# Two-layer trunk: forget-gated attention, gated convolution, squared-ReLU MLPs, gated embeddings

A Trainium2 kernel in Tile, and a series of changes to it. Each change is traced through the code, then its result is given.

The kernel takes 512 tokens of width 1024 through two layers, one with forget-gated attention and one with a gated convolution, each followed by a squared-ReLU MLP and a gated embedding. `fetch` loads weights by DMA into `raws`, `prepare` splits each into an `F32R` high part and a low rest in `pages`, and `mm3` adds three products of such pairs in a PSUM bank. Seven of the eight groups of the MLP down projection and half of the convolution projections use a seven-product scheme whose weight sums come from `add_up` or `derive`. Every tag has a fixed number of slots, waits are generated from the recorded reads and writes, and `put_off` delays a token block's transposes by a count of streamed columns. The SBUF pools take 205.7 KiB of a partition, of which the Trainium skill ("SBUF — State Buffer") states about 208 KiB as usable on trn2.

## The inputs

The reference program's inputs, by name, type and shape:

~~~text
x: float32 [1, 512, 1024]
p: float32 [2, 1, 512, 256]
norm_g: float32 [2, 6, 1024]
w_attn_in: float32 [1, 1024, 3088]
b_forget: float32 [1, 16]
w_attn_out: float32 [1, 1024, 1024]
w_conv_in: float32 [1, 1024, 3072]
conv_w: float32 [1, 3, 1024]
w_conv_out: float32 [1, 1024, 1024]
w_mlp_up: float32 [2, 1024, 4096]
w_mlp_down: float32 [2, 4096, 1024]
w_ple_proj: float32 [2, 256, 1024]
w_ple_gate: float32 [2, 1024, 1024]
~~~

## The kernel

This version passes the check below.

~~~python
from contextlib import ExitStack
import concourse.bass as bass
import concourse.tile as tile
from concourse import mybir
from concourse._compat import with_exitstack
from concourse.masks import make_identity
F32 = mybir.dt.float32
F32R = mybir.dt.float32r
AF = mybir.ActivationFunctionType
ALU = mybir.AluOpType
PSUM = bass.MemoryType.PSUM
DRAM = bass.MemoryType.DRAM
P = 128
D = 1024
S = 512
H = 16
HD = 64
FF = 4096
KT = D // P
NB = S // P
EPS = 1e-6
NEG = -1e30
PUT_OFF = 46000
LAG = 2
AHEAD = 2
PAGES = 60
SUMS = 5
RAWS = 14
LEAD = 1
V_CHUNKS = ((768, 272), (0, 512), (512, 256))
SOON = 8
O_SOON = 1
FEW = 4
BLOCKS = ((0, 0), (1, 0), (0, 1), (1, 1), (2, 1), (3, 1), (2, 0), (3, 0))
EARLY = 4
TURNED = 2
BY_HAND = 2
LEFT = 10
LATE = 0
PRODUCTS = {
    1: ("A11", "B11"), 2: ("A12", "B21"), 3: ("S4", "B22"), 4: ("A22", "T4"),
    5: ("S1", "T1"), 6: ("S2", "T2"), 7: ("S3", "T3"),
}
STEPS = (1, 2, 4, 5, 6, 7, 3)
SEVENS = "cb"
QUARTERS = ("A11", "A12", "S2", "S1", "S3", "S4", "A22")
ON_POOL = ('S3', 'S4')
class Pair:
    def __init__(self, hi, lo):
        self.hi, self.lo = hi, lo
    def at(self, view):
        return Pair(view(self.hi), view(self.lo))
@with_exitstack
def trunk(ctx: ExitStack, tc, x, pT, g, wv, wqk, bf, wo, wci, wcq, cw, wco, wup, wdn, wpp, wpg, out):
    nc = tc.nc
    pool = lambda name, bufs, **k: ctx.enter_context(tc.tile_pool(name=name, bufs=bufs, **k))
    consts = pool("consts", 1)
    raws = pool("raws", RAWS)
    normed = pool("normed", 1)
    pages = pool("pages", PAGES)
    small = pool("small", 8)
    psum = pool("psum", 8, space=PSUM)
    dram = pool("dram", 1, space=DRAM)
    sums = pool("sums", SUMS)
    def page(name, dtype=F32):
        return pages.tile([P, S], dtype, tag="pg", name=name)
    def bank(name):
        return psum.tile([P, S], F32, tag="ps", name=name)
    def stat(name, n=1, dtype=F32):
        return small.tile([P, n], dtype, tag=f"st{n}", name=name, bufs=32 if n == 1 else 8)
    ident = consts.tile([P, P], F32, tag="ident", name="ident")
    make_identity(nc, ident)
    junk = consts.tile([P, S], F32, tag="junk", name="junk")
    neg_half = consts.tile([P, 1], F32, tag="neg_half", name="neg_half")
    nc.gpsimd.memset(neg_half, -0.5)
    loads, order, where, ready, fetched, begun = [], [], {}, {}, [], [0]
    derived, recipes = {}, {}
    last_norm = []
    def plan(key, src):
        where[key] = len(order)
        order.append((key, len(loads)))
        loads.append(src)
    def plan_sums(key, forms, quarters, sums):
        at = {}
        for name, src in quarters:
            at[name] = len(loads)
            loads.append(src)
        for name in forms:
            where[(*key, *name)] = len(order)
            order.append(((*key, *name), at.get(name, key)))
        recipes[key] = at, sums
    def plan_down(l, gr):
        key = "dn", l, gr
        at = {}
        for name, r, c in (("B11", 0, 0), ("B21", 1, 0), ("B22", 1, 1)):
            for p in range(2):
                at[name, p] = len(loads)
                loads.append(wdn[l, c, 4 * gr + 2 * p + r])
        for i in STEPS:
            for p in range(2):
                name = PRODUCTS[i][1]
                where[(*key, name, p)] = len(order)
                order.append(((*key, name, p), at.get((name, p), key)))
        recipes[key] = l, gr
    def add_up(l, gr):
        block = lambda r, c: wdn[l, c, 4 * gr + r : 4 * gr + r + 3 : 2].rearrange("k p c -> p k c")
        B11, B21, B12, B22 = (block(r, c) for c in range(2) for r in range(2))
        T = {}
        for name, first, second in (("T1", B11, B12), ("T3", B12, B22),
                                    ("T2", B22, "T1"), ("T4", B21, "T2")):
            T[name] = t = sums.tile([P, 2, S], F32, tag="sum", name=f"{name}_{l}_{gr}")
            nc.sync.dma_start(t, first)
            second = T[second] if isinstance(second, str) else second
            nc.gpsimd.dma_start(t, second, accum_op=ALU.add)
        for name, t in T.items():
            for p in range(2):
                derived["dn", l, gr, name, p] = t[:, p, :]
    def plan_sevens(key, srcs):
        plan_sums(
            key,
            [(f,) for f in QUARTERS],
            [((name,), src) for name, src in zip(("A11", "A12", "A21", "A22"), srcs)],
            [
                ((name,), (a,), (b,), op)
                for name, a, b, op in (
                    ("S1", "A21", "A22", ALU.add), ("S2", "S1", "A11", ALU.subtract),
                    ("S3", "A11", "A21", ALU.subtract), ("S4", "A12", "S2", ALU.subtract),
                )
            ],
        )
    def fetch(upto):
        while len(fetched) < min(upto, len(loads)):
            n = len(fetched)
            raw = raws.tile([P, S], F32, tag="raw", name=f"raw{n}")
            fetched.append(raw)
            src = loads[n]
            nc.sync.dma_start(raw[:, : src.shape[-1]], src)
    def derive(key):
        if key[0] == "dn":
            add_up(*recipes.pop(key))
            return
        at, sums = recipes.pop(key)
        fetch(max(at.values()) + 1)
        B = {name: fetched[n][:, :S] for name, n in at.items()}
        for name, a, b, op in sums:
            t = page("_".join(str(u) for u in (*key, *name)))
            derived[(*key, *name)] = t
            B[name] = t[:, :S]
            ins = nc.gpsimd.tensor_tensor(out=B[name], in0=B[a], in1=B[b], op=op)
            if last_norm:
                tc.add_manual_dep(
                    ins.ins, last_norm.pop().ins.name,
                    mybir.DependencyInfo(mybir.DependencyClass.Sync, mybir.DependencyReason.DATA),
                )
    def prepare(upto):
        while begun[0] < min(upto, len(order)):
            n = begun[0]
            begun[0] += 1
            key, at = order[n]
            for of in (key[:3], key[:2]):
                if of in recipes:
                    derive(of)
            hi, lo = page(f"wh{n}", F32R), page(f"wl{n}", F32R)
            if isinstance(at, tuple):
                raw, w = derived.pop(key), S
                eng = nc.gpsimd if key[0] == "dn" or key[-1] in ON_POOL else nc.vector
            else:
                fetch(at + 1)
                raw, eng, w = fetched[at], nc.vector, loads[at].shape[-1]
                fetched[at] = None
            split(hi[:, :w], lo[:, :w], raw[:, :w], eng)
            ready[key] = Pair(hi[:, :w], lo[:, :w])
    def wide(*key, soon=SOON):
        prepare(where[key] + 1 + soon)
        return ready[key]
    def narrow(*key, k, c, soon=SOON):
        c += k % 2 * 256
        return wide(*key, k // 2, soon=soon).at(lambda u: u[:, c : c + P])
    for l in range(2):
        if l == 0:
            for c, (_, width) in enumerate(V_CHUNKS):
                for k in range(KT * width // 512 if width < 272 else KT):
                    plan(("v", c, k), wv[c][k])
            for i in range(KT):
                for j in range(4):
                    plan(("qk", i, j), wqk[i, j])
            for k in range(KT):
                for n in range(2):
                    plan(("o", n, k), wo[n, k])
        else:
            for s, key in enumerate((("cu", 0), ("b", 0), ("cu", 1))):
                for j in range(4):
                    plan((*key, j), wci[s, j])
            for i in range(2, KT, 2):
                for name in "ucb":
                    s = "cub".index(name)
                    if name in SEVENS:
                        plan_sevens((name, i), [wcq[i // 2 - 1, s, j] for j in range(4)])
                    else:
                        for j in range(4):
                            plan((name, i, j), wcq[i // 2 - 1, s, j])
            for n in range(2):
                for k in range(KT):
                    plan(("co", n, k), wco[n, k])
        for gr in range(8):
            for i in range(2):
                for j in range(4):
                    plan(("up", l, 2 * gr + i, j), wup[l, 2 * gr + i, j])
            if gr < 7:
                plan_down(l, gr)
                continue
            for n in range(2):
                for f in range(4):
                    plan(("dn", l, gr, n, f), wdn[l, n, 4 * gr + f])
        for k in range(2):
            plan(("p", l, k), pT[l, :, k, :])
        for n in range(2):
            for k in range(2):
                plan(("pp", l, n, k), wpp[l, n, k])
        for n in range(2):
            for k in range(KT):
                plan(("pg", l, n, k), wpg[l, n, k])
    streamed, later = [0], []
    def put_off(key, work, columns=PUT_OFF):
        later.append((streamed[0] + columns, key, work))
    def due():
        while later and later[0][0] <= streamed[0]:
            later.pop(0)[2]()
    def need(*keys):
        while any(k in keys for _, k, _ in later):
            later.pop(0)[2]()
    def mm3(ps, a, b, start, stop):
        nc.tensor.matmul(ps, a.hi, b.hi, start=start, stop=False)
        nc.tensor.matmul(ps, a.lo, b.hi, start=False, stop=False)
        nc.tensor.matmul(ps, a.hi, b.lo, start=False, stop=stop)
        streamed[0] += 3 * ps.shape[-1]
        due()
    def split(hi, lo, src, eng=nc.vector):
        nc.scalar.copy(hi, src)
        eng.tensor_tensor(out=lo, in0=src, in1=hi.bitcast(F32), op=ALU.subtract)
    def gain(l, i):
        ts = [page(f"g{l}_{i}_{n}") for n in range(2)]
        for n in range(2):
            nc.sync.dma_start(
                ts[n][:, :S],
                g[6 * l + i : 6 * l + i + 1, n * S : (n + 1) * S].partition_broadcast(P),
            )
        return ts
    def rstd(parts, name):
        v, y = stat(f"{name}_v"), stat(f"{name}_y")
        nc.gpsimd.tensor_scalar(
            out=v, in0=parts[0], scalar1=parts[1], scalar2=EPS, op0=ALU.add, op1=ALU.add
        )
        nc.gpsimd.tensor_tensor(out=y, in0=v, in1=neg_half, op=ALU.pow)
        return y
    def squares(src, name):
        ss = stat(name)
        nc.scalar.activation(junk, src, AF.Square, scale=D**-0.5, accum_out=ss)
        return ss
    def stats(t, xs, name):
        return rstd([squares(xs[n][:, :S], f"{name}_q{n}_{t}") for n in range(2)], f"{name}_r{t}")
    def scaled(t, n, xs, r, gB, name):
        h = page(f"{name}_h{t}_{n}")
        last_norm[:] = [nc.vector.scalar_tensor_tensor(
            out=h[:, :S], in0=xs[n][:, :S], scalar=r, in1=gB[n][:, :S],
            op0=ALU.mult, op1=ALU.mult,
        )]
        return h
    def turned(t, n, h, name):
        ps = bank(f"{name}_p{t}_{n}")
        for j in range(4):
            nc.tensor.transpose(ps[:, j * P : (j + 1) * P], h[:, j * P : (j + 1) * P], ident)
        return ps
    def keep(t, n, ps, hT):
        to = lambda h: h[:, 4 * n : 4 * n + 4, t * P : (t + 1) * P]
        split(to(hT.hi), to(hT.lo), ps.rearrange("p (j c) -> p j c", j=4))
    def pre_norm(t, xs, gB, hT, name, also=lambda t, n, ps: None):
        r = stats(t, xs, name)
        hs = [scaled(t, n, xs, r, gB, name) for n in range(2)]
        def turn():
            for n in range(2):
                ps = turned(t, n, hs[n], name)
                keep(t, n, ps, hT)
                also(t, n, ps)
        put_off(t, turn)
    turned_x = Pair(
        *(normed.tile([P, KT, S], F32R, tag=f"hT{s}", name=f"hT{s}") for s in "hl")
    )
    def gained(m, gB, n, name, out=None):
        mg = page(name) if out is None else out
        nc.vector.tensor_tensor(out=mg[:, :S], in0=m, in1=gB[n][:, :S], op=ALU.mult)
        return mg
    def residual(t, mg, sums, xs, name):
        r = rstd(sums, f"{name}_r{t}")
        for n in range(2):
            nc.vector.scalar_tensor_tensor(
                out=xs[n][:, :S], in0=mg[n][:, :S], scalar=r, in1=xs[n][:, :S],
                op0=ALU.mult, op1=ALU.add,
            )
    def load_x(name, t):
        xs = [page(f"{name}{t}_{n}") for n in range(2)]
        for n in range(2):
            eng = nc.scalar if name == "xa" and n else nc.sync
            eng.dma_start(xs[n][:, :S], x[t * P : (t + 1) * P, n * S : (n + 1) * S])
        return xs
    def tokens_of(pair, t):
        return pair.at(lambda h: h[:, t * P : (t + 1) * P])
    def tokens(pair, k, t):
        return pair.at(lambda h: h[:, k, t * P : (t + 1) * P])
    def soon(t, n):
        return FEW if n else SOON
    def mixer_out(kind, lhs, xs, gB, then, opened):
        mgs, sums = {}, {}
        for t, n in BLOCKS:
            if (t, n) == (2, 0):
                prepare(where[kind, 1, KT - 1] + 1 + SOON)
            at = (t, n) in opened
            ps = opened.pop((t, n)) if at else bank(f"{kind}{n}_{t}")
            for k in range(KT - 1 if at else 0, KT):
                mm3(ps, lhs(k, t), wide(kind, n, k, soon=soon(t, n)), k == 0, k == KT - 1)
            sums[t, n] = squares(ps, f"{kind}s{n}_{t}")
            mgs[t, n] = gained(ps, gB, n, f"{kind}m{n}_{t}")
            if (t, 1 - n) in mgs:
                residual(t, *([d.pop((t, i)) for i in range(2)] for d in (mgs, sums)), xs[t],
                         f"{kind}r")
                then(t)
    def attention(hT, first_x, g0, by_hand):
        b_f = consts.tile([P, H], F32, tag="bf", name="b_f")
        vs = [[page(f"v{t}_{i}", F32R) for i in range(4)] for t in range(NB)]
        n_f = NB * H
        logit = stat("logit", n_f)
        lf = Pair(stat("lf_h", n_f, F32R), stat("lf_l", n_f, F32R))
        neg_c = dram.tile([NB, H, S], F32, tag="neg_c", name="neg_c")
        def logs():
            e, u, lg = stat("f_e", n_f), stat("f_u", n_f), stat("f_l", n_f)
            neg = stat("f_n", n_f)
            nc.vector.tensor_scalar(out=neg, in0=logit, scalar1=-1.0, scalar2=None, op0=ALU.mult)
            nc.vector.tensor_tensor(out=neg, in0=logit, in1=neg, op=ALU.min)
            nc.scalar.activation(e, neg, AF.Exp)
            nc.vector.tensor_scalar(out=u, in0=e, scalar1=1.0, scalar2=None, op0=ALU.add)
            nc.scalar.activation(lg, u, AF.Ln)
            rest, ru = stat("f_r", n_f), stat("f_ru", n_f)
            nc.vector.scalar_tensor_tensor(
                out=rest, in0=u, scalar=-1.0, in1=e, op0=ALU.add, op1=ALU.subtract
            )
            nc.vector.reciprocal(ru, u)
            nc.vector.tensor_tensor(out=rest, in0=rest, in1=ru, op=ALU.mult)
            nc.vector.tensor_tensor(out=lg, in0=lg, in1=rest, op=ALU.subtract)
            logf = stat("logf", n_f)
            nc.vector.scalar_tensor_tensor(
                out=logf, in0=logit, scalar=0.0, in1=lg, op0=ALU.min, op1=ALU.subtract
            )
            split(lf.hi, lf.lo, logf)
        def sums_of_logs(tri):
            ps_c = bank("ps_c")
            for b in range(NB):
                for half in (lf.hi, lf.lo):
                    nc.tensor.matmul(
                        ps_c[:H, b * P :], half[:, b * H : (b + 1) * H], tri[:, : S - b * P],
                        start=b == 0 and half is lf.hi, stop=b == NB - 1 and half is lf.lo,
                    )
            c_T = page("c_T")
            nc.vector.tensor_copy(c_T[:H, :S], ps_c[:H, :])
            for b in range(NB):
                n = (b + 1) * P
                t = page(f"neg_c{b}")
                nc.vector.tensor_scalar(
                    out=t[:H, :n], in0=c_T[:H, :n], scalar1=c_T[:H, b * P : b * P + 1],
                    scalar2=-1.0, op0=ALU.subtract, op1=ALU.mult,
                )
                nc.sync.dma_start(neg_c[b, :, :n], t[:H, :n])
        def values(c, t, soon=SOON, between=None):
            c0, width = V_CHUNKS[c]
            n_v = min(width, D - c0)
            ps = bank(f"v{c}_{t}")
            for k in range(KT):
                if width == 256:
                    w = wide("v", c, k // 2).at(lambda u: u[:, k % 2 * 256 : k % 2 * 256 + 256])
                else:
                    w = wide("v", c, k, soon=soon)
                if k == 5 and between:
                    between()
                mm3(ps[:, :width], tokens(hT, k, t), w, k == 0, k == KT - 1)
            def keep_v():
                if n_v < width:
                    nc.vector.tensor_tensor(
                        out=logit[:, t * H : (t + 1) * H], in0=ps[:, n_v:width], in1=b_f,
                        op=ALU.add,
                    )
                for c1 in range(0, n_v, 256):
                    src = ps[:, c1 : c1 + 256].rearrange("p (i e d) -> p i e d", e=2, d=HD)
                    block = vs[t][(c0 + c1) // 256].rearrange("p (i r) -> p i r", i=2)
                    for e in range(2):
                        hi = block[:, :, 192 * e : 192 * e + HD]
                        lo = block[:, :, 64 + 64 * e : 128 + 64 * e]
                        split(hi, lo, src[:, :, e, :])
            return keep_v
        stacked, probs, outs, both = {}, {}, {}, {}
        def project(i):
            heads = [[page(f"{n}{i}_{e}", F32R) for n in ("qs", "kh", "kl")] for e in range(2)]
            stacked[i] = heads
            for s in (1, 0):
                ps = bank(f"qk{i}_{s}")
                for k in range(KT):
                    mm3(
                        ps, narrow("qk", i, k=k, c=s * P),
                        hT.at(lambda h: h[:, k, :]), k == 0, k == KT - 1,
                    )
                    if k < KT - 1:
                        yield
                for e in range(2):
                    a, b = slice(64 * e, 64 * e + 64), slice(64 - 64 * e, 128 - 64 * e)
                    q, kh, kl = heads[e]
                    if s == 0:
                        nc.scalar.mul(q[a, :S], ps[a, :], HD**-0.5)
                        nc.vector.scalar_tensor_tensor(
                            out=q[b, :S], in0=ps[a, :], scalar=HD**-0.5,
                            in1=q[a, :S].bitcast(F32), op0=ALU.mult, op1=ALU.subtract,
                        )
                    else:
                        split(kh[a, :S], kl[a, :S], ps[a, :])
                        for h in (kh, kl):
                            nc.sync.dma_start(h[b, :S].bitcast(F32), h[a, :S].bitcast(F32))
                yield
        def bias(h):
            i, e = h // 2, h % 2
            if e == 0:
                both[i] = page(f"pr{i}")
            long, rest = page(f"prl{h}"), page(f"prr{h}")
            probs[h] = [
                rest[:, 384:512], both[i][:, 256 * e : 256 * e + 256], rest[:, :384], long[:, :S],
            ]
            for b, pr in enumerate(probs[h]):
                n = (b + 1) * P
                nc.sync.dma_start(pr, neg_c[b, h : h + 1, :n].partition_broadcast(P))
                nc.gpsimd.affine_select(
                    out=pr[:, b * P : n], in_=pr[:, b * P : n], compare_op=ALU.is_ge,
                    fill=NEG, base=0, pattern=[[-1, P]], channel_multiplier=1,
                )
        def scores(h, b):
            q, kh, kl = stacked[h // 2][h % 2]
            n = (b + 1) * P
            nm = max(n, 256)
            pr = probs[h][b]
            ps = bank(f"sc{h}_{b}")
            qb = q[:, b * P : n]
            nc.tensor.matmul(ps[:, :nm], qb, kh[:, :nm], start=True, stop=False)
            nc.tensor.matmul(ps[:, :nm], qb, kl[:, :nm], start=False, stop=True)
            nmx, sm, rs = (stat(f"{s}{h}_{b}") for s in ("nmx", "sm", "rs"))
            nc.vector.tensor_tensor_reduce(
                out=pr, in0=ps[:, :n], in1=pr, scale=-1.0, scalar=3e38, op0=ALU.add,
                op1=ALU.min, accum_out=nmx,
            )
            nc.scalar.activation(pr, pr, AF.Exp, bias=nmx, scale=-1.0, accum_out=sm)
            nc.vector.reciprocal(rs, sm)
            nc.gpsimd.tensor_scalar(out=pr, in0=pr, scalar1=rs, scalar2=None, op0=ALU.mult)
        weights, mixed = {}, {}
        def turn(h, j):
            ps = bank(f"pT{h}_{j}")
            for b in range(j, NB):
                nc.tensor.transpose(
                    ps[:, b * P : (b + 1) * P], probs[h][b][:, j * P : (j + 1) * P], ident
                )
            lo_q = min(j * P, S - 256)
            ph, pl = page(f"ph{h}_{j}", F32R), page(f"pl{h}_{j}", F32R)
            if lo_q < j * P:
                for z in (ph, pl):
                    nc.gpsimd.memset(z[:, lo_q : j * P].bitcast(F32), 0.0)
            split(ph[:, j * P : S], pl[:, j * P : S], ps[:, j * P :])
            weights[h, j] = (ph, pl)
        def mix(h, j):
            e = h % 2
            if j == 0:
                mixed[h] = bank(f"ps_o{h}")
                if e == 0:
                    outs[h // 2] = page(f"oT{h // 2}")
            ps_o = mixed[h]
            lo_q = min(j * P, S - 256)
            v = vs[j][h // 4][:, h % 4 * P : (h % 4 + 1) * P]
            ph, pl = weights.pop((h, j))
            nc.tensor.matmul(ps_o[:, lo_q:], v, ph[:, lo_q:S], start=j == 0, stop=False)
            nc.tensor.matmul(ps_o[:, lo_q:], v, pl[:, lo_q:S], start=False, stop=j == NB - 1)
            if j == NB - 1:
                a, b = slice(64 * e, 64 * e + 64), slice(64 - 64 * e, 128 - 64 * e)
                o2 = page(f"o2{h}")
                nc.scalar.copy(o2[a, :S], ps_o[b, :])
                nc.vector.tensor_tensor(
                    out=outs[h // 2][a, :S], in0=ps_o[a, :], in1=o2[a, :S], op=ALU.add
                )
                if e == 1:
                    complete.append(h // 2)
                    split_o()
        banks_o = {}
        oT, complete, streaming = [], [], [True]
        def split_o():
            if streaming:
                return
            if not oT:
                oT.append(turned_x)
            while complete:
                k = complete.pop(0)
                split(oT[0].hi[:, k, :], oT[0].lo[:, k, :], outs.pop(k)[:, :S])
        def out_part(ts, ks):
            streaming.clear()
            split_o()
            for k in ks:
                for t in ts:
                    for n in range(2):
                        if (t, n) not in banks_o:
                            banks_o[t, n] = bank(f"o{n}_{t}")
                        w = wide("o", n, k, soon=O_SOON)
                        mm3(banks_o[t, n], tokens(oT[0], k, t), w, k == 0, False)
                        yield
        def stream():
            for i in range(1, KT):
                yield from project(i)
            yield from out_part((0,), range(6))
            yield from out_part((1,), range(6))
            prepare(where["o", 1, KT - 1] + 1)
            yield from out_part((0, 1), (6,))
        nc.sync.dma_start(b_f, bf[0:1, :].partition_broadcast(P))
        name = "n0"
        E, done_v = mybir.EngineType, []
        def rows(t):
            r = stats(t, first_x[t], name)
            return [scaled(t, n, first_x[t], r, g0, name) for n in range(2)]
        def turn_rows(t, hs):
            for n in range(2):
                keep(t, n, turned(t, n, hs[n], name), hT)
        with tc.manual_schedule(engines={E.PE, E.DVE, E.Activation}):
            r = stats(0, first_x[0], name)
            prepare(3)
            hs = {0: [scaled(0, n, first_x[0], r, g0, name) for n in range(2)]}
            prepare(4)
            for n in range(2):
                keep(0, n, turned(0, n, hs[0][n], name), hT)
                prepare(5 + n)
            prepare(KT)
            hs[1] = rows(1)
            hs[2] = rows(2)
            for t in range(NB):
                between = (lambda: turn_rows(t + 1, hs[t + 1])) if t + 1 < NB else None
                done_v.append(values(0, t, 0, between))
                if t + 3 < NB:
                    hs[t + 3] = rows(t + 3)
                if t:
                    prepare(KT + 3 * t)
                    done_v.pop(0)()
        done_v.pop(0)()
        tri = page("tri", F32R)
        ones = page("ones")
        nc.gpsimd.memset(ones[:, :S], 1.0)
        nc.gpsimd.affine_select(
            out=ones[:, :S], in_=ones[:, :S], compare_op=ALU.is_ge, fill=0.0, base=0,
            pattern=[[1, S]], channel_multiplier=-1,
        )
        nc.vector.tensor_copy(tri[:, :S], ones[:, :S])
        logs()
        for t in range(NB):
            values(1, t)()
            if t == 2:
                sums_of_logs(tri)
        bias(0)
        bias(1)
        for t in range(NB):
            values(2, t)()
        for _ in project(0):
            pass
        main = stream()
        for _ in range(8):
            next(main)
        n_sc, done = 4 * H, 8
        for c in range(-8, n_sc + LAG):
            if c == n_sc - BY_HAND:
                by_hand.enter_context(tc.manual_schedule(engines={E.PE}))
            share = 2 * (c + 9) if c < n_sc - 16 else 112 + (c - n_sc + 17) * (28 - LEFT) // (15 + LAG)
            while done < share + AHEAD:
                next(main, None)
                done += 1
            if 0 <= c < n_sc:
                turn(c // 4, c % 4)
            if c >= LAG:
                mix((c - LAG) // 4, (c - LAG) % 4)
            if c + 8 < n_sc:
                scores((c + 8) // 4, c % 4)
            if c % 4 == 0 and 1 < (c + 8) // 4 + LEAD < H:
                bias((c + 8) // 4 + LEAD)
        for _ in main:
            pass
        return oT[0], banks_o
    def conv(hT, full):
        taps = consts.tile([P, KT, 3], F32, tag="taps", name="taps")
        nc.sync.dma_start(taps, cw)
        ys = []
        def project(key, s, name, lo, hi):
            need(*range(lo // P, hi // P))
            ps = bank(name)
            for k in range(KT):
                mm3(
                    ps[:, : hi - lo], narrow(*key, k=k, c=s * P),
                    hT.at(lambda h: h[:, k, lo:hi]), k == 0, k == KT - 1,
                )
            return ps
        T = {}
        def sums_of_tokens():
            for name, a, b in (("T1", "B12", "B11"), ("T2", "B22", "T1"),
                               ("T3", "B22", "B12"), ("T4", "B21", "T2")):
                for q in range(2):
                    full[name, q] = page(f"{name}f{q}")
                    t = full[name, q][:, :S]
                    nc.vector.tensor_tensor(
                        out=t, in0=full[a, q][:, :S], in1=full[b, q][:, :S], op=ALU.subtract
                    )
                    T[name, q] = Pair(page(f"{name}h{q}", F32R), page(f"{name}l{q}", F32R))
                    split(T[name, q].hi[:, :S], T[name, q].lo[:, :S], t)
        def second(name, k):
            if name[0] == "T":
                return T[name, k // 2].at(lambda u: u[:, k % 2 * 256 : k % 2 * 256 + 256])
            k, t = k + 4 * (name[1] == "2"), 256 * (name[2] == "2")
            return hT.at(lambda u: u[:, k, t : t + 256])
        def sevens(key, name):
            out = [page(f"{name}{e}") for e in range(2)]
            L, R = slice(0, 256), slice(256, S)
            def products(*pairs):
                ps = bank(f"{name}_{pairs[0][0]}")
                for (a, b), c in zip(pairs, (L, R)):
                    for k in range(4):
                        w = wide(*key, a).at(lambda u: u[:, k * P : (k + 1) * P])
                        mm3(ps[:, c], w, second(b, k), k == 0, k == 3)
                return ps
            add = lambda out, x, y: nc.vector.tensor_tensor(out=out, in0=x, in1=y, op=ALU.add)
            ps = products(("A11", "B11"), ("A12", "B21"))
            u = page(f"{name}u")
            u2, u34 = u[:, L], page(f"{name}v")
            nc.scalar.copy(u2, ps[:, L])
            add(out[0][:, L], ps[:, R], u2)
            p65 = products(("S2", "T2"), ("S1", "T1"))
            add(u2, p65[:, L], u2)
            add(u34[:, R], p65[:, R], u2)
            p73 = products(("S3", "T3"), ("S4", "B22"))
            add(u34[:, L], p73[:, L], u2)
            add(out[1][:, R], p65[:, R], u34[:, L])
            add(out[0][:, R], p73[:, R], u34[:, R])
            ps = products(("A22", "T4"))
            add(out[1][:, L], ps[:, L], u34[:, L])
            return out
        def taps_of(i, z, y, b, lo, hi):
            n = hi - lo
            a = page(f"za{i}_{lo}")
            nc.scalar.mul(a[:, :n], z[:, lo:hi], taps[:, i, 2:3])
            for w in (1, 0):
                c = max(2 - w - lo, 0)
                nc.vector.scalar_tensor_tensor(
                    out=a[:, c:n], in0=z[:, lo + c + w - 2 : hi + w - 2],
                    scalar=taps[:, i, w : w + 1], in1=a[:, c:n], op0=ALU.mult, op1=ALU.add,
                )
            nc.vector.tensor_tensor(out=a[:, :n], in0=b[:, :n], in1=a[:, :n], op=ALU.mult)
            split(y.hi[:, lo:hi], y.lo[:, lo:hi], a[:, :n])
        def times(out, x, y):
            nc.vector.tensor_tensor(out=out, in0=x, in1=y, op=ALU.mult)
        for i0 in range(0, KT, 2):
            zs = [page(f"z{i}") for i in (i0, i0 + 1)]
            both = [Pair(page(f"yh{i}", F32R), page(f"yl{i}", F32R)) for i in (i0, i0 + 1)]
            if i0 == 0:
                for lo, hi in ((0, 256), (256, 512)):
                    n = hi - lo
                    for e in range(2):
                        c = project(("cu", e), 0, f"c{e}_{lo}", lo, hi)
                        u = project(("cu", e), 1, f"u{e}_{lo}", lo, hi)
                        cs = page(f"cs{e}_{lo}")
                        nc.scalar.copy(cs[:, :n], c[:, :n])
                        times(zs[e][:, lo:hi], u[:, :n], cs[:, :n])
                        if e:
                            need(*range(NB))
                            if lo == 0:
                                sums_of_tokens()
                        b = project(("b", 0), e, f"b{e}_{lo}", lo, hi)
                        taps_of(e, zs[e], both[e], b, lo, hi)
            else:
                got = {}
                for name in "ucb":
                    if name in SEVENS:
                        got[name] = [o[:, :S] for o in sevens((name, i0), f"{name}{i0}")]
                    else:
                        got[name] = [
                            project((name, i0), e, f"{name}{i0 + e}", 0, S) for e in range(2)
                        ]
                    if name == "u" and name not in SEVENS:
                        us = [page(f"us{i0 + e}")[:, :S] for e in range(2)]
                        for e in range(2):
                            nc.scalar.copy(us[e], got["u"][e])
                        got["u"] = us
                    if name == "c":
                        for e in range(2):
                            times(zs[e][:, :S], got["c"][e], got["u"][e])
                for e in range(2):
                    taps_of(i0 + e, zs[e], both[e], got["b"][e], 0, S)
            ys += both
        return lambda k, t: tokens_of(ys[k], t)
    def mlp(l, hT, xs, then, late):
        acc = {}
        def square(out, r):
            nc.scalar.activation(out, r, AF.Square)
        def up(gr, done, soon=lambda f: SOON):
            for lo, hi in ((0, 256), (256, 512)) if gr == 0 else ((0, 512),):
                n = hi - lo
                for f in range(4):
                    need(*range(lo // P, hi // P), *(range(NB) if f == 3 else ()))
                    ps = bank(f"up{l}_{gr}_{f}_{lo}")
                    for k in range(KT):
                        mm3(
                            ps[:, :n], narrow("up", l, 2 * gr + f // 2, k=k, c=f % 2 * P, soon=soon(f)),
                            hT.at(lambda h: h[:, k, lo:hi]), k == 0, k == KT - 1,
                        )
                    r = page(f"r{l}_{gr}_{f}_{lo}")
                    nc.scalar.activation(r[:, :n], ps[:, :n], AF.Relu)
                    done(f, lo, hi, r)
        def halves(gr, f, names, src, A):
            w = S // 2 * len(names)
            part = Pair(*(page(f"{names[0]}{s}{l}_{gr}_{f}", F32R) for s in "hl"))
            split(part.hi[:, :w], part.lo[:, :w], src[:, :w])
            for name, c in zip(names, (slice(0, S // 2), slice(S // 2, S))):
                A[name, f // 2] = part.at(lambda h: h[:, c])
        def quarters(gr, f, q, s, A):
            L, R = slice(0, S // 2), slice(S // 2, S)
            sums = lambda out, a, b, op: nc.gpsimd.tensor_tensor(out=out, in0=a, in1=b, op=op)
            if f % 2 == 0:
                s[f] = page(f"s34{l}_{gr}_{f}")
                sums(s[f][:, L], q[f][:, R], q[f][:, L], ALU.subtract)
                return
            left, right = q[f - 1], q[f]
            halves(gr, f, ("A12", "A22"), right, A)
            s12, s34 = page(f"s12{l}_{gr}_{f}"), s[f - 1]
            sums(s12[:, L], right[:, R], left[:, R], ALU.subtract)
            sums(s12[:, R], s12[:, L], left[:, L], ALU.add)
            sums(s34[:, R], right[:, L], s12[:, R], ALU.subtract)
            halves(gr, f, ("S1", "S2"), s12, A)
            halves(gr, f, ("S3", "S4"), s34, A)
        def down(gr, A):
            for i in STEPS:
                a_name, b_name = PRODUCTS[i]
                banks = [bank(f"dn{l}_{gr}_{i}{s}") for s in range(2)]
                for p in range(2):
                    w = wide("dn", l, gr, b_name, p)
                    for s in range(2):
                        mm3(
                            banks[s], A[a_name, p].at(lambda h: h[:, s * P : (s + 1) * P]), w,
                            p == 0, p == 1,
                        )
                for s in range(2):
                    if gr == 0:
                        acc[i, s] = page(f"acc{l}_{i}_{s}")
                        nc.scalar.copy(acc[i, s][:, :S], banks[s])
                    else:
                        a = acc[i, s][:, :S]
                        nc.vector.tensor_tensor(out=a, in0=banks[s], in1=a, op=ALU.add)
        def combine():
            for s in range(2):
                for to, i, j, op in (
                    (2, 2, 1, ALU.add), (6, 6, 1, ALU.subtract), (7, 7, 6, ALU.add),
                    (4, 4, 7, ALU.subtract), (6, 6, 5, ALU.subtract), (3, 3, 6, ALU.add),
                    (5, 7, 5, ALU.subtract),
                ):
                    a, b, c = (acc[k, s][:, :S] for k in (to, i, j))
                    nc.gpsimd.tensor_tensor(out=a, in0=b, in1=c, op=op)
            return {
                (2 * half + s, n): acc[i, s]
                for s in range(2) for i, half, n in ((2, 0, 0), (3, 0, 1), (4, 1, 0), (5, 1, 1))
            }
        for gr in range(7):
            A, s, q = {}, {}, {f: page(f"q{l}_{gr}_{f}") for f in range(4)}
            def done(f, lo, hi, r):
                square(q[f][:, lo:hi], r[:, : hi - lo])
                if lo == 0 and f % 2 == 0:
                    halves(gr, f, ("A11",), q[f], A)
                if hi == S:
                    quarters(gr, f, q, s, A)
            up(gr, done)
            down(gr, A)
        total, hs, gB = combine(), [], []
        def done(f, lo, hi, r):
            h = Pair(*(page(f"h{s}{l}_{f}", F32R) for s in "hl"))
            nc.scalar.activation(h.hi[:, :S], r[:, :S], AF.Square)
            sq = page(f"q{l}_{f}")
            square(sq[:, :S], r[:, :S])
            nc.vector.tensor_tensor(
                out=h.lo[:, :S], in0=sq[:, :S], in1=h.hi[:, :S].bitcast(F32), op=ALU.subtract
            )
            hs.append(h)
            if f == LATE:
                gB.extend(late())
        up(7, done, lambda f: SOON + 2 * f)
        for t in range(NB):
            banks = [bank(f"dn{l}_7_{t}_{n}") for n in range(2)]
            for f, n in [(f, n) for f in range(4) for n in range(2)] if t == 0 else [
                (f, n) for n in range(2) for f in range(4)
            ]:
                w = wide("dn", l, 7, n, f, soon=14)
                mm3(banks[n], tokens_of(hs[f], t), w, f == 0, f == 3)
            for n in range(2):
                a = total[t, n][:, :S]
                nc.vector.tensor_tensor(out=a, in0=banks[n], in1=a, op=ALU.add)
            fs = [total[t, n][:, :S] for n in range(2)]
            sums = [squares(f, f"fs{l}_{t}_{n}") for n, f in enumerate(fs)]
            mg = [gained(f, gB, n, None, total[t, n]) for n, f in enumerate(fs)]
            residual(t, mg, sums, xs[t], f"mr{l}")
            then(t)
    def ple(l, hT, xs, gB, then):
        def proj(t, n):
            pe = bank(f"pp{l}_{n}_{t}")
            for k in range(2):
                mm3(
                    pe, tokens_of(wide("p", l, k), t),
                    wide("pp", l, n, k), k == 0, k == 1,
                )
            return pe
        early = []
        for i, (t, n) in enumerate(BLOCKS[:EARLY]):
            if i == TURNED:
                need(BLOCKS[0][0])
            early.append(proj(t, n))
        mgs, sums = {}, {}
        for t, n in BLOCKS:
            need(t)
            if (t, n) == (2, 0):
                prepare(where["pg", l, 1, KT - 1] + 1 + SOON)
            pe = early.pop(0) if early else None
            if pe is None and l == 1 and (t, n) == BLOCKS[-1]:
                pe = proj(t, n)
            ps = bank(f"pg{l}_{n}_{t}")
            for k in range(KT):
                w = wide("pg", l, n, k, soon=soon(t, n))
                mm3(ps, tokens(hT, k, t), w, k == 0, k == KT - 1)
            gate = page(f"gate{l}_{n}_{t}")
            nc.scalar.activation(gate[:, :S], ps, AF.Sigmoid)
            pe = pe or proj(t, n)
            e = page(f"e{l}_{n}_{t}")
            nc.vector.tensor_tensor(out=e[:, :S], in0=pe, in1=gate[:, :S], op=ALU.mult)
            sums[t, n] = squares(e[:, :S], f"es{l}_{n}_{t}")
            mgs[t, n] = gained(e[:, :S], gB, n, f"em{l}_{n}_{t}")
            if (t, 1 - n) in mgs:
                residual(t, *([d.pop((t, i)) for i in range(2)] for d in (mgs, sums)), xs[t],
                         f"er{l}")
                then(t)
    one = page("one")
    nc.vector.memset(one[:1, :P], 1.0)
    rows = [page(f"row{n}") for n in range(2)]
    for n in range(2):
        nc.gpsimd.dma_start(rows[n][:1, :], g[0:1, n * S : (n + 1) * S])
    with tc.manual_schedule(engines={mybir.EngineType.SP, mybir.EngineType.Activation}):
        first_x = [load_x("xa", 0)]
        fetch(4)
        first_x.append(load_x("xc", 1))
        fetch(KT)
        first_x += [load_x("xc", t) for t in (2, 3)]
    g0 = [bank(f"g0_{n}") for n in range(2)]
    for n in range(2):
        nc.tensor.matmul(g0[n], one[:1, :P], rows[n][:1, :], start=True, stop=True)
    kept = dram.tile([2, NB, 2, P, S], F32, tag="kept", name="kept")
    hT = turned_x
    by_hand = ExitStack()
    lhs, opened = attention(hT, first_x, g0, by_hand)
    oT = lhs
    lhs = lambda k, t: tokens(oT, k, t)
    kind = "o"
    xs = [load_x("xb", t) for t in range(NB)]
    for l in range(2):
        if l == 1:
            lhs, kind, opened = conv(hT, full), "co", {}
        g1, g2 = gain(l, 1), gain(l, 2)
        hT = turned_x
        mixer_out(
            kind, lhs, xs, g1, lambda t: pre_norm(t, xs[t], g2, hT, f"n2{l}"), opened
        )
        by_hand.close()
        h2 = hT
        hT = turned_x
        g4 = []
        for t in range(NB):
            for n in range(2):
                nc.sync.dma_start(kept[l, t, n], xs[t][n][:, :S])
        def late():
            for t in range(NB):
                for n in range(2):
                    xs[t][n] = page(f"xd{l}_{t}_{n}")
                    nc.sync.dma_start(xs[t][n][:, :S], kept[l, t, n])
            g3 = gain(l, 3)
            g4.extend(gain(l, 4))
            return g3
        mlp(l, h2, xs, lambda t: pre_norm(t, xs[t], g4, hT, f"n4{l}"), late)
        h4 = hT
        g5 = gain(l, 5)
        if l == 0:
            g0 = gain(1, 0)
            hT = turned_x
            full = {}
            def quarters(t, n, ps):
                for q in range(2):
                    at = f"B{n + 1}{t // 2 + 1}", q
                    if t % 2 == 0:
                        full[at] = page(f"{at[0]}f{q}")
                    to = full[at][:, :S].rearrange("p (k c) -> p k c", k=2)
                    nc.scalar.copy(
                        to[:, :, t % 2 * P : (t % 2 + 1) * P],
                        ps[:, q * 256 : q * 256 + 256].rearrange("p (k c) -> p k c", k=2),
                    )
            then = lambda t: pre_norm(t, xs[t], g0, hT, "n0b", quarters)
        else:
            def then(t):
                for n in range(2):
                    nc.sync.dma_start(
                        out[t * P : (t + 1) * P, n * S : (n + 1) * S], xs[t][n][:, :S]
                    )
        ple(l, h4, xs, g5, then)
def layout(x, p, norm_g, w_attn_in, b_forget, w_attn_out, w_conv_in, conv_w, w_conv_out,
           w_mlp_up, w_mlp_down, w_ple_proj, w_ple_gate):
    import numpy as np
    def tiles(w, k, c):
        K, C = w.shape
        t = w.reshape(K // (P * k), k, P, C // c, c).transpose(3, 0, 2, 1, 4)
        return t.reshape(C // c, K // (P * k), P, k * c)
    wa = np.asarray(w_attn_in)[0]
    got = {"x": np.asarray(x)[0], "g": np.asarray(norm_g).reshape(12, D)}
    got["pT"] = np.asarray(p)[:, 0].reshape(2, S, 2, P).transpose(0, 3, 2, 1)
    for c, (c0, w) in enumerate(V_CHUNKS):
        got[f"wv{c}"] = tiles(wa[:, 2 * D + c0 : 2 * D + c0 + w], 2 if w == 256 else 1, w)[0]
    qk = np.concatenate(
        [wa[:, :D].reshape(D, KT, P), wa[:, D : 2 * D].reshape(D, KT, P)], axis=2
    ).reshape(D, 2 * D)
    got["wqk"] = tiles(qk, 2, 256)
    got["bf"] = np.asarray(b_forget)
    got["wo"] = tiles(np.asarray(w_attn_out)[0], 1, S)
    b, c, u = (np.asarray(w_conv_in)[0].reshape(D, 3, KT // 2, 2, P)[:, s] for s in range(3))
    ci = np.stack([c[:, :, 0], u[:, :, 0], b[:, :, 0], b[:, :, 1], c[:, :, 1], u[:, :, 1]], axis=2)
    got["wci"] = tiles(ci.reshape(D, 3 * D), 2, 256)[:3]
    s3 = np.stack([c, u, b])[:, :, 1:].reshape(3, 2, 4, P, KT // 2 - 1, 2, P)
    sevens = s3.transpose(4, 0, 5, 1, 3, 2, 6).reshape(KT // 2 - 1, 3, 4, P, S)
    plain = s3.reshape(3, 4, 2, P, KT // 2 - 1, 2, P).transpose(4, 0, 1, 3, 2, 5, 6)
    plain = plain.reshape(KT // 2 - 1, 3, 4, P, S)
    is7 = np.array([s in SEVENS for s in "cub"])[None, :, None, None, None]
    got["wcq"] = np.where(is7, sevens, plain)
    got["cw"] = np.asarray(conv_w)[0].reshape(3, KT, P).transpose(2, 1, 0)
    got["wco"] = tiles(np.asarray(w_conv_out)[0], 1, S)
    up, dn = np.asarray(w_mlp_up), np.asarray(w_mlp_down)
    got["wup"] = np.stack([tiles(up[l], 2, 256) for l in range(2)])
    got["wdn"] = np.stack([tiles(dn[l], 1, S) for l in range(2)])
    got["wpp"] = np.stack([tiles(np.asarray(w_ple_proj)[l], 1, S) for l in range(2)])
    got["wpg"] = np.stack([tiles(np.asarray(w_ple_gate)[l], 1, S) for l in range(2)])
    return {k: np.ascontiguousarray(v) for k, v in got.items()}
def kernel(**inputs):
    import concourse.bacc as bacc
    from concourse.bass_utils import run_bass_kernel_spmd
    arrays = layout(**inputs)
    nc = bacc.Bacc("TRN2", target_bir_lowering=False, num_devices=1)
    aps = {
        n: nc.dram_tensor(f"in_{n}", a.shape, mybir.dt.from_np(a.dtype), kind="ExternalInput").ap()
        for n, a in arrays.items()
    }
    aps["wv"] = [aps.pop(f"wv{c}") for c in range(3)]
    out = nc.dram_tensor("out_0", (S, D), F32, kind="ExternalOutput").ap()
    with tile.TileContext(nc, schedule_with_timeline_sim=True) as tc:
        trunk(tc, **aps, out=out)
    r = run_bass_kernel_spmd(nc, [{f"in_{n}": a for n, a in arrays.items()}], core_ids=[0])
    return r.results[0]["out_0"].reshape(1, S, D)
~~~

## The check

Each version is built for the chip and then run in the instruction-level simulator with its race detector on. The run must end, and the outputs must be finite and agree with the reference within bounds. A version can fail by a data race (a PSUM bank conflict among them), a semaphore race, a deadlock, NaN or inf, wrong values, a read of memory that it has not written, or a refusal by the build. The simulator fills memory that was never written with NaN and refuses most reads of bytes that still belong to an earlier tile. Tile gives a tile its slot at its first write; tiles of one tag take their slots in the order in which the code first writes them, while other ready work may be reordered; a deadlock over slots is found when the kernel is built.

## Change 1, to the kernel above

~~~diff
--- before.py
+++ after.py
@@ -23,8 +23,8 @@
 PUT_OFF = 46000
 LAG = 2
 AHEAD = 2
-PAGES = 60
-SUMS = 5
+PAGES = 62
+SUMS = 6
 RAWS = 14
 LEAD = 1
 V_CHUNKS = ((768, 272), (0, 512), (512, 256))
~~~

The change raises `PAGES` from 60 to 62 and `SUMS` from 5 to 6, which enlarges the `pages` and `sums` pools. Two things are to be checked: whether the enlarged pools fit in each SBUF partition beside `raws`, `normed`, `consts` and `small`, and whether the four tiles that `add_up` writes per group take slots of `sums` whose earlier readers can all finish.

The SBUF pools are opened in the order `consts`, `raws`, `normed`, `pages`, `small`, and `sums` last. A `[P, S]` F32 tile takes 2 KiB of a partition, so `raws` takes 14 × 2 = 28 KiB and `pages` 62 × 2 = 124 KiB. The two tags of `normed` take 16 KiB each. `consts` holds 2.69 KiB, and `small` 3 KiB: 32 slots of `st1` padded to 32 bytes and 8 of `st64` at 256. Together that is 189.7 KiB, which leaves about 18.3 KiB of the 208 usable. Six `[P, 2, S]` tiles at 4 KiB need 24 KiB, so `sums` has no room.

`add_up` writes four tiles per group, and in `order` the splits of all four stand before the group's `B22` entries and so before the next group. Four slots would cover their readers, so rotation is no obstacle. The build refuses the kernel because the pool cannot be placed.

Verdict: the build refuses it.

Result: the version was refused by the build.

~~~text
ValueError: Not enough space for pool "sums" with 24 kb per partition, max_allocated=0 in MemoryType.SB. There was 18.15625 kb per partition left
  Pool allocated at kernel.py:56
  line 962, in kernel: trunk(tc, **aps, out=out)
~~~

## Change 2, to the kernel above

~~~diff
--- before.py
+++ after.py
@@ -24,8 +24,8 @@
 LAG = 2
 AHEAD = 2
 PAGES = 60
-SUMS = 5
-RAWS = 14
+SUMS = 6
+RAWS = 12
 LEAD = 1
 V_CHUNKS = ((768, 272), (0, 512), (512, 256))
 SOON = 8
@@ -440,12 +440,11 @@
         def scores(h, b):
             q, kh, kl = stacked[h // 2][h % 2]
             n = (b + 1) * P
-            nm = max(n, 256)
             pr = probs[h][b]
             ps = bank(f"sc{h}_{b}")
             qb = q[:, b * P : n]
-            nc.tensor.matmul(ps[:, :nm], qb, kh[:, :nm], start=True, stop=False)
-            nc.tensor.matmul(ps[:, :nm], qb, kl[:, :nm], start=False, stop=True)
+            nc.tensor.matmul(ps[:, :n], qb, kh[:, :n], start=True, stop=False)
+            nc.tensor.matmul(ps[:, :n], qb, kl[:, :n], start=False, stop=True)
             nmx, sm, rs = (stat(f"{s}{h}_{b}") for s in ("nmx", "sm", "rs"))
             nc.vector.tensor_tensor_reduce(
                 out=pr, in0=ps[:, :n], in1=pr, scale=-1.0, scalar=3e38, op0=ALU.add,
~~~

The change sets `SUMS` to 6 and `RAWS` to 12, and has `scores` multiply `n` columns instead of at least 256, so block 0 streams 128. Two things are to be checked: whether 12 slots of `raws` suffice for the loads that `fetch` and `derive` hold at once, and whether the `F32R` matmuls at `n` of 128 are accepted and fill all of `ps[:, :n]` that `tensor_tensor_reduce` reads.

`prepare` calls `fetch(at + 1)` for an ordinary weight and splits it at once, so such a load stands alone. The prologue writes eight loads through `fetch(4)` and `fetch(KT)` before any split, and `derive` fetches four quarters together once all earlier loads are read. Eight unread loads are the most, of 12 slots, so each new load finds a slot whose readers stand earlier in the code. The pools take 24 + 32 + 120 + 24 KiB plus 5.7 for `consts` and `small`, 205.7 of about 208 usable.

From block 1 on, `n` is at least 256, so only block 0 narrows, to 128 columns. An `F32R` matmul of 128 columns already stands in `sums_of_logs`, where `tri[:, : S - b * P]` is that wide at `b` of 3. In `scores` the `kh` matmul with `start=True` writes `ps[:, :128]`, and the `kl` matmul adds to the same columns. `tensor_tensor_reduce` reads `ps[:, :n]`, those 128 and no more.

Verdict: it passes the check.

Result: the version passed the check.

## Change 3, to the kernel above

~~~diff
--- before.py
+++ after.py
@@ -23,8 +23,8 @@
 PUT_OFF = 46000
 LAG = 2
 AHEAD = 2
-PAGES = 60
-SUMS = 5
+PAGES = 66
+SUMS = 6
 RAWS = 14
 LEAD = 1
 V_CHUNKS = ((768, 272), (0, 512), (512, 256))
~~~

The change raises `PAGES` from 60 to 66 and `SUMS` from 5 to 6, with `RAWS` and all other pools left as they were. Two things are to be checked: whether the tiles written by `add_up` rotate through six `sums` slots without reuse before their last read, and whether the total of `pages`, `sums`, `raws`, `normed`, `consts` and `small` stays within the usable bytes of a partition.

`add_up` writes `T1`, `T3`, `T2` and `T4` when a group's first `dn` entry is prepared. Their readers are the accumulating DMAs that use `T1` and `T2` as sources and the splits of the two halves of each tile. In `order` those splits stand after the group's `B21` entries and before its `B22` entries, and the next group's `add_up` follows them. At most four tiles are unread at once, so a rotation over six slots is sound.

The total is another matter. `pages` takes 66 × 2 = 132 KiB, `raws` 14 × 2 = 28 KiB, `normed` two tags of 16 KiB, and `consts` with `small` 5.7 KiB: 197.7 KiB, all opened ahead of `sums`. About 10.3 KiB of the 208 usable remains, room for two tiles of `[P, 2, S]` at 4 KiB each. Six of them need 24 KiB, which brings the sum to 221.7 KiB. The pool `sums` cannot be placed and the build refuses the kernel.

Verdict: the build refuses it.

Result: the version was refused by the build.

~~~text
ValueError: Not enough space for pool "sums" with 24 kb per partition, max_allocated=0 in MemoryType.SB. There was 10.15625 kb per partition left
  Pool allocated at kernel.py:56
  line 962, in kernel: trunk(tc, **aps, out=out)
~~~

## Change 4, to the kernel above

~~~diff
--- before.py
+++ after.py
@@ -23,8 +23,8 @@
 PUT_OFF = 46000
 LAG = 2
 AHEAD = 2
-PAGES = 60
-SUMS = 5
+PAGES = 58
+SUMS = 6
 RAWS = 14
 LEAD = 1
 V_CHUNKS = ((768, 272), (0, 512), (512, 256))
~~~

The change lowers `PAGES` from 60 to 58 and raises `SUMS` from 5 to 6, moving 4 KiB per partition from one pool to the other. Two things are to be checked: whether 58 slots of tag `pg` cover the pages live at the fullest point without a cycle of waits, and whether `add_up`, able to start earlier with six `sums` slots, keeps each accumulating DMA behind the load of its tile.

`put_off` sets token block 2's turn 46000 columns after `ple` block `(2, 0)`. Block `(3, 0)` streams 15360, and the five `project` calls from `c0_0` to `u1_0` stream 6144 each. The sum, 46080, passes the mark at the last `mm3` of `u1_0`, so `B12f0` and `B12f1` are written before `cs1_0` and `z1`. The transposes that read the remaining `n0b_h` pages can run ahead into their banks and release those pages. At `B12f1` the live pages are then 40 of 20 weight pairs (12 needed again at `lo` 256, eight ahead), `S3` and `S4`, eight of `xs`, four of `B11` and `B21`, `z0`, `yh0`, `yl0` and `B12f0`. That is all 58 slots.

The first to come free are the weights of `("cu", 0)`, after `u0_256`. All eight banks are first written ahead of it: `c1_0`, `u1_0`, `n0b_p2_0`, `n0b_p2_1`, `n0b_p3_0`, `n0b_p3_1`, `b1_0`, `c0_256`. Their readers write `B12f1` or later pages, so no bank returns, `u0_256` never starts, and no page returns.

In `add_up` each accumulating DMA writes its load's tile, which orders the two. The circle remains.

Verdict: it deadlocks.

Result: the version deadlocked.

~~~text
DeadlockException: Deadlock detected!
Tile T2_1_1_10430 (needed by I-10431, InstDMACopy from kernel.py::112) is waiting for a slot of tag 'sum' of pool 'sums' (bufs=6); all of that tag's slots are held by T1_1_0_9870, T1_1_1_10424, T2_1_0_9876, T3_1_0_9873, T3_1_1_10427, T4_1_0_9879.
Tile u0_256_8120 (needed by I-8121, InstMatmult from kernel.py::233) is waiting for a slot of tag 'ps' of pool 'psum' (bufs=8); all of that tag's slots are held by b1_0_8063, c0_256_8095, c1_0_7890, n0b_p2_0_7972, n0b_p2_1_7983, n0b_p3_0_7997, n0b_p3_1_8006, u1_0_7947.
[cut]
~~~

## Change 5, on top of change 2

~~~diff
--- before.py
+++ after.py
@@ -23,9 +23,8 @@
 PUT_OFF = 46000
 LAG = 2
 AHEAD = 2
-PAGES = 60
-SUMS = 6
-RAWS = 12
+PAGES = 70
+RAWS = 14
 LEAD = 1
 V_CHUNKS = ((768, 272), (0, 512), (512, 256))
 SOON = 8
@@ -61,7 +60,6 @@
     small = pool("small", 8)
     psum = pool("psum", 8, space=PSUM)
     dram = pool("dram", 1, space=DRAM)
-    sums = pool("sums", SUMS)
     def page(name, dtype=F32):
         return pages.tile([P, S], dtype, tag="pg", name=name)
     def bank(name):
@@ -90,31 +88,21 @@
             order.append(((*key, *name), at.get(name, key)))
         recipes[key] = at, sums
     def plan_down(l, gr):
-        key = "dn", l, gr
-        at = {}
-        for name, r, c in (("B11", 0, 0), ("B21", 1, 0), ("B22", 1, 1)):
-            for p in range(2):
-                at[name, p] = len(loads)
-                loads.append(wdn[l, c, 4 * gr + 2 * p + r])
-        for i in STEPS:
-            for p in range(2):
-                name = PRODUCTS[i][1]
-                where[(*key, name, p)] = len(order)
-                order.append(((*key, name, p), at.get((name, p), key)))
-        recipes[key] = l, gr
-    def add_up(l, gr):
-        block = lambda r, c: wdn[l, c, 4 * gr + r : 4 * gr + r + 3 : 2].rearrange("k p c -> p k c")
-        B11, B21, B12, B22 = (block(r, c) for c in range(2) for r in range(2))
-        T = {}
-        for name, first, second in (("T1", B11, B12), ("T3", B12, B22),
-                                    ("T2", B22, "T1"), ("T4", B21, "T2")):
-            T[name] = t = sums.tile([P, 2, S], F32, tag="sum", name=f"{name}_{l}_{gr}")
-            nc.sync.dma_start(t, first)
-            second = T[second] if isinstance(second, str) else second
-            nc.gpsimd.dma_start(t, second, accum_op=ALU.add)
-        for name, t in T.items():
-            for p in range(2):
-                derived["dn", l, gr, name, p] = t[:, p, :]
+        plan_sums(
+            ("dn", l, gr),
+            [(PRODUCTS[i][1], p) for i in STEPS for p in range(2)],
+            [
+                ((name, p), wdn[l, c, 4 * gr + 2 * p + r])
+                for name, r, c in (("B11", 0, 0), ("B21", 1, 0), ("B12", 0, 1), ("B22", 1, 1))
+                for p in range(2)
+            ],
+            [
+                ((name, p), (a, p), (b, p), ALU.subtract)
+                for p in range(2)
+                for name, a, b in (("T1", "B12", "B11"), ("T3", "B22", "B12"),
+                                   ("T2", "B22", "T1"), ("T4", "B21", "T2"))
+            ],
+        )
     def plan_sevens(key, srcs):
         plan_sums(
             key,
@@ -136,9 +124,6 @@
             src = loads[n]
             nc.sync.dma_start(raw[:, : src.shape[-1]], src)
     def derive(key):
-        if key[0] == "dn":
-            add_up(*recipes.pop(key))
-            return
         at, sums = recipes.pop(key)
         fetch(max(at.values()) + 1)
         B = {name: fetched[n][:, :S] for name, n in at.items()}
@@ -163,7 +148,7 @@
             hi, lo = page(f"wh{n}", F32R), page(f"wl{n}", F32R)
             if isinstance(at, tuple):
                 raw, w = derived.pop(key), S
-                eng = nc.gpsimd if key[0] == "dn" or key[-1] in ON_POOL else nc.vector
+                eng = nc.gpsimd if (key[0] == "dn" and key[2] > 0) or key[-1] in ON_POOL else nc.vector
             else:
                 fetch(at + 1)
                 raw, eng, w = fetched[at], nc.vector, loads[at].shape[-1]
@@ -237,7 +222,7 @@
         due()
     def split(hi, lo, src, eng=nc.vector):
         nc.scalar.copy(hi, src)
-        eng.tensor_tensor(out=lo, in0=src, in1=hi.bitcast(F32), op=ALU.subtract)
+        return eng.tensor_tensor(out=lo, in0=src, in1=hi.bitcast(F32), op=ALU.subtract)
     def gain(l, i):
         ts = [page(f"g{l}_{i}_{n}") for n in range(2)]
         for n in range(2):
~~~

The change removes the `sums` pool and `add_up`, forms `T1` to `T4` by Pool subtractions into pages through `plan_sums`, sets `PAGES` to 70 and `RAWS` to 14, and returns the subtraction from `split`. Two things are to be checked: whether the signs of the new `T1` to `T4` agree with `quarters` and `combine` in `mlp`, and whether `raws` and `pages` hold a group's eight loads and eight sums without deadlock.

`quarters` still builds `S1` as A22 − A21, by `sums(s12[:, L], right[:, R], left[:, R], ALU.subtract)`, `S2` as S1 + A11 and `S4` as A12 − S2. `combine` still forms the block of half 0 and `n` 1 as products 3 + 6 − 1 − 5. The new recipe has `T1` = B12 − B11 and `T2` = B22 − T1. Products 3 and 6 then give (A12 − S2)·B22 + S2·(B22 − T1) = A12·B22 − S2·T1. Taking off S1·T1 and A11·B11 leaves A12·B22 − A11·B12 − 2·S1·(B12 − B11). The block must be A11·B12 + A12·B22, so the signs disagree in each of the seven groups that use the scheme.

`derive` fetches a group's eight loads together, after all earlier ones are read: eight of 14 slots. In `down`, 14 accumulators, 16 pages of `A`, 18 of prepared weights and at most eight sums make no more than 56 of 70 pages. The kernel therefore gets through these groups and delivers wrong MLP outputs.

Verdict: it gives wrong values.

Result: the version gave wrong values.

~~~text
output 0 (1, 512, 1024): relative error 7.530e-01 (under 2e-2 is asked for); farthest at (0, 171, 707): -4.984742164611816 for 7.320499420166016
~~~
